# A change to a kernel

A Trainium2 kernel in raw Bass. Each change is traced through the code before it is run; then its result is given, and at the end why.

## The inputs

From the reference program:

~~~python
D_MODEL = 1024
BATCH = 1
SEQ = 1024
DEPTH = 2
DEC_BATCH = 8
DEC_SEQ = 1
PAST_LEN = 2048
PAGE_SIZE = 128
N_META = 16
QBLK = 128
N_BUCKETS = 32
MAX_DIST = 128
EPS = 1e-6
A_HEADS = 8
A_KV = 2
A_GROUP = A_HEADS // A_KV
A_DH = 64
A_DV = 2 * A_DH
A_WIDTH = A_HEADS * A_DV
B_HEADS = 4
B_DK = 128
B_DV = 128
B_WIDTH = B_HEADS * B_DV
B_QKV = 2 * B_HEADS * B_DK + B_WIDTH
CONV_W = 4
GDN_CHUNK = 64
C_HEADS = 8
C_KV = 2
C_GROUP = C_HEADS // C_KV
C_DH = 128
C_WIDTH = C_HEADS * C_DH
IDX_HEADS = 8
IDX_DIM = 64
TOPK_MAX = 256
N_BIAS_HEADS = A_HEADS
N_EVEN = (DEPTH + 1) // 2
N_ODD = DEPTH // 2
EVEN_COLS = (A_HEADS * 2 * A_DH, A_KV * 2 * A_DH, A_KV * A_DV, A_WIDTH, B_QKV, B_WIDTH, B_HEADS, B_HEADS)
ODD_COLS = (C_HEADS * C_DH, C_KV * C_DH, C_KV * C_DH, C_WIDTH, IDX_HEADS * IDX_DIM, IDX_DIM, IDX_HEADS)
kernel_name = 'hybrid_diffattn_gdn_dsa_step'
~~~

The reference program's inputs, by name, type and shape:

~~~text
x_prompt: float32 [1, 1024, 1024]
x_sample: float32 [8, 1, 1024]
cache_a_k: float32 [1, 160, 128, 2, 2, 64]
cache_a_v: float32 [1, 160, 128, 2, 128]
state_b_s: float32 [1, 8, 4, 128, 128]
state_b_conv: float32 [1, 8, 3, 1536]
cache_c_k: float32 [1, 160, 128, 2, 128]
cache_c_v: float32 [1, 160, 128, 2, 128]
cache_c_idx: float32 [1, 160, 128, 64]
page_table: int32 [8, 16]
meta: float32 [16, 1024]
bias_table: float32 [32, 8]
final_norm: float32 [1024]
norm_e: float32 [1, 1024]
w_in_e: float32 [1, 1024, 4616]
w_out_e: float32 [1, 1536, 1024]
lam_q1: float32 [1, 64]
lam_k1: float32 [1, 64]
lam_q2: float32 [1, 64]
lam_k2: float32 [1, 64]
subln_a: float32 [1, 128]
conv_b: float32 [1, 4, 1536]
a_log_b: float32 [1, 4]
dt_bias_b: float32 [1, 4]
norm_b: float32 [1, 128]
norm_o: float32 [1, 1024]
w_in_o: float32 [1, 1024, 3144]
w_out_o: float32 [1, 1024, 1024]
~~~

## The kernel

This version passes the check below. Parts that the changes do not touch are left out, as marked.

~~~python
from contextlib import ExitStack
import numpy as np
import concourse.bass as bass
import concourse.mybir as mybir
F32 = mybir.dt.float32
I32 = mybir.dt.int32
BF16 = mybir.dt.bfloat16
ALU = mybir.AluOpType
ACT = mybir.ActivationFunctionType
AX = mybir.AxisListType.X
P = 128
D = 1024
KC = D // P
N_META, SEQ, NB = 16, 1024, 8
L = N_META + SEQ
T = L + NB
FULL = L // P
TAIL = L - FULL * P
LAST = T - FULL * P
NT = FULL + 1
EPS = 1e-6
PAGE, N_PAGES = 128, 16
PAST = PAGE * N_PAGES
H, KV, G = 8, 2, 4
LAM_INIT = 0.8 - 0.6
B_H = 4
CONV = 4
TOPK = 256
NEG = -1e30
SAMPLE_ROW = 32
SLICES = [(0, 350), (350, 350), (700, 348)]
FAR = FULL * P + P - 1
# ... lines 33 to 47 left out
class Steps:
    def __init__(self, eng, sem, base=0):
        self.eng, self.sem, self.base, self.n = eng, sem, base, 0
    def after(self, ins):
        self.n += 1
        ins.then_inc(self.sem, 1)
        self.eng.wait_ge(self.sem, self.base + self.n)
# ... lines 55 to 58 left out
def front(nc, m, io, w, tok, next_load):
# ... lines 60 to 68 left out
    with ExitStack() as own:
        E = own.enter_context
        sb = lambda name, shape: E(nc.sbuf_tensor("fr_" + name, shape, F32))
# ... lines 72 to 77 left out
        s = {x: m.sem("fr_" + x) for x in names.split()}
# ... lines 79 to 314 left out
    rows = E(nc.sbuf_tensor(f"{tag}_rows", [P, 2, KC, P], F32)) if rows is None else rows
# ... lines 316 to 318 left out
        m.sem(f"{tag}_{x}") for x in ("rows", "product", "act_out", "dve_out"))
# ... lines 320 to 419 left out
        for part in parts:
# ... lines 421 to 469 left out
def feature_units(nc, m, w, first, dest, tag, w_in):
    tiles = dest.shape[1]
# ... lines 472 to 495 left out
def gate_programs(own, nc, m, io):
# ... lines 497 to 505 left out
    def load(sp):
# ... lines 507 to 510 left out
        sp.dma_start(m.gates[0:TAIL, FULL, :], m.tok[FULL * P:L, c0:c0 + 8]).then_inc(raw_in, 16)
# ... lines 512 to 525 left out
        steps = Steps(dve, step)
# ... lines 527 to 531 left out
        steps.after(nc.vector.scalar_tensor_tensor(out=x[:], in0=x[:], scalar=0.0, in1=e[:], op0=ALU.max,
                                                   op1=ALU.add))
        steps.after(nc.vector.scalar_tensor_tensor(out=m.gates[:, :, 0:4], in0=x[:], scalar=-1.0,
                                                   in1=head(rate[:]), op0=ALU.mult, op1=ALU.mult))
# ... lines 536 to 538 left out
def convolve_and_normalise(nc, m, io, w_in):
# ... lines 540 to 542 left out
    with ExitStack() as own:
# ... lines 544 to 548 left out
        ys = E(nc.sbuf_tensor("cv_ys", [P, 2, NF, NB], F32))
# ... lines 550 to 562 left out
        with nc.Block() as block:
# ... lines 564 to 621 left out
            def _(act):
# ... lines 623 to 628 left out
                nc.scalar.activation(m.mixT[:, :, L:T], ys[:, 0], ACT.Silu).then_inc(silued, 1)
                out = 0
                for f in range(NF):
                    act.wait_ge(conv_out, f + 1)
                    nc.scalar.activation(m.mixT[:, f, 0:L], y[:, f % 2], ACT.Silu).then_inc(silued, 1)
# ... lines 634 to 651 left out
            def _(dve):
# ... lines 653 to 658 left out
                for r in range(3):
                    steps.after(nc.vector.tensor_tensor(ys[:, 1], old[:, :, :, r], w(r), ALU.mult))
                    ins = nc.vector.tensor_tensor(ys[:, 0], ys[:, 0], ys[:, 1], ALU.add)
                    if r < 2:
                        steps.after(ins)
                ins.then_inc(sample_out, 1)
                dve.sem_inc(silued, 1)
                n0 = steps.n
                with dve.Fori(0, NF // 2) as i:
                    steps = Steps(dve, conv_step, 6 * i + n0)
                    for s in range(2):
# ... lines 670 to 674 left out
                        for k in range(1, CONV):
                            ins = nc.vector.scalar_tensor_tensor(out=y[:, s:s + 1, k:L], in0=x(0, L - k),
# ... lines 677 to 680 left out
                        ins.then_inc(conv_out, 1)
                dve.wait_ge(rooted, NS)
                nc.vector.reciprocal(root[:], root[:]).then_inc(inverse, 1)
                for j in range(NQK * NS):
                    n, (t0, tn) = j // NS, SLICES[j % NS]
                    dve.wait_ge(widened, j + 1)
                    part = m.mixT[:, n, t0:t0 + tn]
                    nc.vector.tensor_tensor(part, part, m.ps[:, WIDE[j % 2], 0:tn], ALU.mult).then_inc(scaled, 1)
                gates_dve(dve)
def delta_prompt(nc, m, io):
    HG = B_H // 2
    CHUNKS = [(c, c * P, P if c < FULL else TAIL) for c in range(NT)]
    with ExitStack() as own:
        E = own.enter_context
        sb = lambda name, shape: E(nc.sbuf_tensor("dp_" + name, shape, F32))
# ... lines 696 to 707 left out
        SUM, REST, TOTAL = 0, 1, 2
# ... lines 709 to 719 left out
        z = {x: m.sem("dp_" + x) for x in names.split()}
# ... lines 721 to 746 left out
        with nc.Block() as block:
# ... lines 748 to 808 left out
            def _(act):
# ... lines 810 to 815 left out
                def rows_of(c, C):
                    for g in both:
                        act.wait_ge(s[g]["turn_mm"], c + 1)
                        for h in range(HG):
# ... lines 820 to 823 left out
                            at = 4 + HG * g + h
# ... lines 825 to 1155 left out
class DeltaSamples:
    NS = NB * B_H
    SPREAD, OUT, SUMS, KS, GATE = (7, 6), 6, 7, 6, 7
    GATE_AT = 192
    def __init__(self, nc, m, io, E, wide, turned):
        sb = lambda name, shape: E(nc.sbuf_tensor("ds_" + name, shape, F32))
# ... lines 1162 to 1171 left out
        self.s = {x: m.sem("ds_" + x) for x in names.split()}
    def load(self, sp):
# ... lines 1174 to 1176 left out
        sp.dma_start(self.gate, m.tok[L:T, TOK_R:TOK_R + 512]).then_inc(s["in_"], 16)
# ... lines 1178 to 1191 left out
    def gates(self, pe):
        pe.wait_ge(self.s["rs_out"], 1)
        for h in range(B_H):
            at = self.GATE_AT + h * NB
# ... lines 1196 to 1223 left out
        V, m, s = self.nc.vector, self.m, self.s
        self.steps = steps = Steps(dve, s["own_step"])
# ... lines 1226 to 1233 left out
        V, s = self.nc.vector, self.s
# ... lines 1235 to 1242 left out
        V, m, s = self.nc.vector, self.m, self.s
# ... lines 1244 to 1257 left out
    def finish(self, dve):
        V, m, s, steps = self.nc.vector, self.m, self.s, self.steps
# ... lines 1260 to 1266 left out
        out = m.actT[:, H:H + B_H, L:T].rearrange("p h b -> p b h")
# ... lines 1268 to 1274 left out
def store_kv(sp, m, outs):
    for prompt, samples, rows in outs:
        sp.dma_start(prompt[0:FULL * P].rearrange("(t p) c -> p t c", p=P), rows[:, 0:FULL, :]).then_inc(m.s_out, 16)
        sp.dma_start(prompt[FULL * P:L], rows[0:TAIL, FULL, :]).then_inc(m.s_out, 16)
# ... lines 1279 to 1316 left out
def prompt_attention(nc, m, tok, diff, out_gain, outs):
    NC = 2 if diff else 1
    TURN = 2 if diff else 1
    tag = "aa" if diff else "ac"
    NEAR = 2 * P
    LATE = 6 if diff else 5
    with ExitStack() as own:
        E = own.enter_context
        sb = lambda name, shape: E(nc.sbuf_tensor(f"{tag}_{name}", shape, F32))
        bias = sb("bias", [P, H, NEAR])
        prob = sb("prob", [P, 2, NC, L])
        mix = sb("mix", [P, 2, L]) if diff else None
# ... lines 1329 to 1337 left out
        tiles = [] if diff else selected(m)
        if not diff:
            wmax = max(x.shape[-1] for x, _ in tiles)
            hits = E(nc.sbuf_tensor("ac_hits", [P, 2, wmax], BF16))
            equal, rank = sb("equal", [P, wmax]), sb("rank", [P, wmax])
            neg, count, left = sb("neg", [P, 1]), sb("count", [P, len(tiles)]), sb("left", [P, len(tiles)])
# ... lines 1344 to 1346 left out
        s = {x: m.sem(f"{tag}_{x}") for x in names.split()}
# ... lines 1348 to 1355 left out
        for n, (p, _) in enumerate(heads):
            for k, (w0, w1) in enumerate(chunks[n]):
# ... lines 1358 to 1367 left out
        def region(n, c, k, w0, w1):
            p = heads[n][0]
            bank = 2 * ((chunks_before[n] + k) % 2) + c if diff else p.regions[n % 2]
            at = bank * 512 - chunks[n][k][0]
            return m.ps[:].rearrange("p b c -> p (b c)")[0:p.R, at + w0:at + w1]
# ... lines 1373 to 1383 left out
        def marks_at(stage, first, count):
            at = {mark_head(j, first + k): (j, k) for j in range(len(tiles)) for k in range(count)}
            return lambda n: stage(*at[n]) if n in at else None
        with nc.Block() as block:
# ... lines 1388 to 1428 left out
            def _(pe):
# ... lines 1430 to 1435 left out
                def scores(n):
# ... lines 1437 to 1446 left out
                    for k, (w0, w1) in enumerate(chunks[n]):
# ... lines 1448 to 1450 left out
                        for c in range(NC):
                            half = slice(64 * c, 64 * c + 64)
# ... lines 1453 to 1497 left out
            def _(act):
                def exps(n):
                    p, h = heads[n]
                    for c in range(NC):
                        act.wait_ge(s["lowest"], NC * n + c + 1)
                        dst = prob[0:p.R, n % 2, c, 0:p.W]
                        nc.scalar.activation(dst, dst, ACT.Exp, scale=-1.0, bias=mx[0:p.R, n % 2, 2, c:c + 1],
                                             accum_out=den[0:p.R, n % 4, c:c + 1]).then_inc(s["exp_half"], 1)
                def copy_turned(n):
                    p, h = heads[n]
                    for k, (b0, bn) in enumerate(p.groups):
# ... lines 1509 to 1532 left out
                def restore(j, k=0):
                    x, rows = tiles[j]
                    nc.scalar.activation(x[0:rows], x[0:rows], ACT.Copy, scale=m.sign[0:rows, j:j + 1])\
                        .then_inc(s["restored"], 1)
                def write(j, k):
                    x, rows = tiles[j]
                    act.wait_ge(s["marked"], j + 1)
                    nc.scalar.activation(x[0:rows], hits[0:rows, j % 2, 0:x.shape[-1]], ACT.Identity, scale=-NEG,
# ... lines 1541 to 1547 left out
                pipeline(0, N, [(marks_at(lambda j, k: restore(j + 2) if j + 2 < len(tiles) else None, 6, 1), 0),
# ... lines 1549 to 1551 left out
            def _(dve):
# ... lines 1553 to 1556 left out
                def maxima(n):
                    p, h = heads[n]
                    near = max(0, p.q0 - P)
                    at = near - p.q0 + P
                    low = lambda j, c: mx[0:p.R, n % 2, j, c:c + 1]
                    out = lambda c, w0, w1: prob[0:p.R, n % 2, c, w0:w1]
                    bias_p = bias[0:p.R, h, at:at + p.W - near]
# ... lines 1564 to 1567 left out
                    if not diff and p.t >= 2:
# ... lines 1569 to 1571 left out
                        part = region(n, 0, 0, near, p.W)
                        nc.vector.tensor_tensor(part, part, bias_p, ALU.add).then_inc(s["near_out"], 1)
                        dve.wait_ge(s["near_out"], n - 2 * H + 1)
                        nc.vector.tensor_tensor_reduce(out=out(0, 0, p.W), in0=region(n, 0, 0, 0, p.W),
                                                       in1=m.chosen[p.t][0:p.R, 0:p.W], scale=-1.0, scalar=LOW,
                                                       op0=ALU.add, op1=ALU.min, accum_out=low(2, 0))\
                            .then_inc(s["lowest"], 1)
                        return
                    for k, (w0, w1) in enumerate(chunks[n]):
                        dve.wait_ge(s["scores_mm"], chunks_before[n] + k + 1)
                        far = min(w1, near)
                        for c in range(NC):
                            if far > w0:
                                if k:
                                    dve.wait_ge(s["far_out"], far_out[n, 0, c])
                                nc.vector.tensor_scalar(out(c, w0, far), region(n, c, k, w0, far), -1.0,
                                                        low(0, c) if k else LOW, ALU.mult, ALU.min,
                                                        accum_out=low(k, c)).then_inc(s["far_out"], 1)
                        if w1 < p.W:
                            continue
                        for c in range(NC):
# ... lines 1593 to 1595 left out
                            nc.vector.tensor_tensor_reduce(out=out(c, near, p.W), in0=region(n, c, k, near, p.W),
# ... lines 1597 to 1599 left out
                                                           accum_out=low(2, c)).then_inc(s["lowest"], 1)
# ... lines 1601 to 1617 left out
                def gated(p):
                    R, w = p.R, (slice(0, p.R), p.t % 2)
# ... lines 1620 to 1634 left out
                def mark(j, k):
                    x, rows = tiles[j]
                    w, done = x.shape[-1], MARK_OPS * j
                    G_, Q, K = hits[0:rows, j % 2, 0:w], equal[0:rows, 0:w], rank[0:rows, 0:w]
# ... lines 1639 to 1644 left out
                    elif k == 1:
                        V.tensor_scalar(G_, x[0:rows], t, None, ALU.is_gt, ALU.add, accum_out=count[0:rows, j:j + 1])\
                            .then_inc(s["mark_step"], 1)
                    elif k == 2:
                        dve.wait_ge(s["mark_step"], done + 2)
                        V.tensor_scalar(left[0:rows, j:j + 1], count[0:rows, j:j + 1], -1.0, float(TOPK), ALU.mult,
# ... lines 1651 to 1662 left out
class PageRing:
    QP = 4
    def __init__(self, m, cache_k, cache_v, slots, tag, per=N_PAGES):
# ... lines 1666 to 1674 left out
        self.split = N_PAGES // per
        self.k_units = 2 * (N_PAGES // self.QP) * self.split
        self.units = self.k_units + NB * self.split
    def page(self, eng, dst, cache, index, sem):
        at = eng.value_load(self.m.pages[0:1, index:index + 1], min_val=0, max_val=cache.shape[0] - 1)
        eng.dma_start(dst, cache[bass.ds(at, 1), :, :].rearrange("o t c -> t (o c)")).then_inc(sem, 16)
    def load_unit(self, eng, u, js, landed):
# ... lines 1682 to 1684 left out
        whole, first = u // self.split, self.per * (u % self.split)
        for k in js:
            dst, j = self.pages[:, slot, k, :], first + k
            if u < self.k_units:
                b, at = 2 * (j // self.QP) + whole % 2, self.QP * (whole // 2) + j % self.QP
                self.page(eng, dst, self.cache_k, b * N_PAGES + at, landed[slot])
            else:
                self.page(eng, dst, self.cache_v, whole * N_PAGES - self.k_units // self.split * N_PAGES + j,
# ... lines 1693 to 1697 left out
def last_tile_attention(nc, m, tok, diff, out_gain, ring, more=None):
    NC = 2 if diff else 1
    tag = "la" if diff else "lc"
    R, q0, W, NEAR = TAIL * G, FULL * P, L, P + TAIL
    SPANS = [(w, min(w + 512, W)) for w in range(0, W, 512)]
    PER = 5
    with ExitStack() as own:
        E = own.enter_context
        sb = lambda name, shape: E(nc.sbuf_tensor(f"{tag}_{name}", shape, F32))
# ... lines 1707 to 1714 left out
        s = {x: m.sem(f"{tag}_{x}") for x in names.split()}
        scores = lambda c, w0, w1: m.ps[:].rearrange("p b c -> p (b c)")[0:R, 3 * 512 * c + w0:3 * 512 * c + w1]
        by_head = lambda ap: ap.rearrange("p (r j) -> p j r", j=G)
        with nc.Block() as block:
            @block.sync
            def _(sp):
                sp.dma_start(sel[:], m.sel_tail).then_inc(s["sel_in"], 16)
                for r in range(TAIL):
                    rows = slice(r * G, r * G + G)
                    at = FAR - P - r
                    sp.dma_start(bias[rows], m.bias[:, at:at + NEAR].rearrange("(k j) e -> j k e", j=G))\
# ... lines 1726 to 1777 left out
            def _(act):
# ... lines 1779 to 1782 left out
                for n in range(KV):
                    for c in range(NC):
                        act.wait_ge(s["maxed"], NC * n + c + 1)
                        last = nc.scalar.activation(prob[:, c, :], scores(c, 0, W), ACT.Exp, bias=mx[:, c:c + 1],
                                                    accum_out=den[:, c:c + 1])
# ... lines 1788 to 1811 left out
            def _(dve):
# ... lines 1813 to 1818 left out
                for n in range(KV):
                    for c in range(NC):
                        k = NC * n + c + 1
                        dve.wait_ge(s["scores_mm"], k)
                        part = scores(c, W - NEAR, W)
                        V.tensor_tensor(part, part, bias[:, n, :], ALU.add).then_inc(s["near_out"], 1)
# ... lines 1825 to 1852 left out
def add_tail(nc, m, h, bank, step, step_sem):
    r = LAST
    for part in range(2):
        for j in range(2):
            row = 64 * part + 32 * j
            half = h[:, 512 * j:512 * j + 512]
            last = nc.vector.tensor_tensor(half, half, m.ps[row:row + r, bank + j, :], ALU.add)
            if part == 0:
# ... lines 1861 to 1863 left out
def project_tail(nc, m, wt, chunks, bank):
    half = chunks // 2
    for c in range(half):
        for side in range(2):
            for j in range(2):
                row, at = 64 * side + 32 * j, half * side + c
                last = nc.tensor.matmul(m.ps[row:row + LAST, bank + j, :], m.actT[:, at, FULL * P:FULL * P + LAST],
                                        wt(at)[:, j * 512:(j + 1) * 512], start=(c == 0), stop=(c == half - 1))
# ... lines 1872 to 1902 left out
def first_samples_and_middle(nc, m, io, tok, ring, w_in):
    CH, NC, RB, QP, COLS = 12, 2, 16, 4, 32
    RG, R, NO, PAIRS, RING = G * NC, NB * RB, NB * H, NB // 2, ring.slots
    K_UNITS, UNITS, N_PT = ring.k_units, ring.units, N_PAGES // QP
    BANK, OWN, GATES, TURN, FOLD, SUM, ROWS = 4, 6, 7, (6, 7), 6, 7, 2
# ... lines 1908 to 1911 left out
    with ExitStack() as own:
        E = own.enter_context
        sb = lambda name, shape: E(nc.sbuf_tensor(f"fm_{name}", shape, F32))
# ... lines 1915 to 1918 left out
        prob = sb("prob", [R, PAST + NB])
        probT, newT = sb("probT", [P, N_PAGES, NO]), sb("newT", [P, NO])
        part = sb("part", [P, 2, KV * P])
# ... lines 1922 to 1936 left out
        s = {x: m.sem("fm_" + x) for x in names.split()}
# ... lines 1938 to 1949 left out
        with nc.Block() as block:
            @block.sync
            def _(sp):
# ... lines 1953 to 1960 left out
                sp.dma_start(vnew[0:NB], tok[L:T, TOK_V:TOK_V + KV * P]).then_inc(s["small_in"], 16)
                sp.dma_start(gate[:], tok[L:T, TOK_G:TOK_G + D]).then_inc(s["small_in"], 16)
# ... lines 1963 to 2015 left out
                sp.dma_start(index[FULL * P:L, :], k_tok[0:TAIL, FULL, :]).then_inc(m.s_out, 16)
# ... lines 2017 to 2027 left out
            def _(pe):
                extra = dict(stop=True, skip_group_check=True)
# ... lines 2030 to 2055 left out
                def own_keys(_):
                    pe.wait_ge(s["small_in"], 16 * n_small)
                    nc.tensor.matmul(m.ps[0:R, 3, 512 - PAGE:512], sel_h[:], near[:, 0:PAGE], start=False, **extra)
                    nc.tensor.matmul(m.ps[0:R, OWN, 0:NB], sel_b[:], own_mask[:], start=True, stop=True)
                    nc.tensor.matmul(m.ps[0:R, OWN, 0:NB], sel_h[:], near[:, PAGE:PAGE + 1].to_broadcast([H, NB]),
                                     start=False, **extra)
                    for b in range(NB):
                        for g in range(KV):
                            row = COLS * (b // 2)
                            last = nc.tensor.matmul(m.ps[row:row + COLS, OWN, 0:NB], qz[:, KV * b + g, :],
                                                    m.kT[:, g, L:T], start=False, **extra)
                    last.then_inc(s["last_mm"], 1)
                    delta.gates(pe)
                    for n in range(H):
                        at = 64 + n * NB
                        last = nc.tensor.transpose(m.ps[:, GATES, at:at + NB], gate[:, n * P:(n + 1) * P],
                                                   m.ident[0:NB, 0:NB])
                    last.then_inc(s["gate_mm"], 1)
                def turn(j):
# ... lines 2075 to 2083 left out
                    else:
                        last = nc.tensor.transpose(m.ps[0:NB, TURN[j % 2], 0:R], prob[:, PAST:PAST + NB],
                                                   m.ident[0:R, 0:R])
                    last.then_inc(s["pt_mm"], 1)
                def values(v):
# ... lines 2089 to 2095 left out
                    quad = slice(COLS * (b // 4), COLS * (b // 4) + COLS)
# ... lines 2097 to 2105 left out
                def folded(b):
                    pe.wait_ge(s["part_out"], b + 1)
                    for g in range(KV):
                        at, col = b * H + g * G, b % 4 * H + g * G
                        last = nc.tensor.matmul(m.ps[:, FOLD, at:at + G], part[:, b % 2, g * P:(g + 1) * P],
                                                fold[:, col:col + G], start=True, stop=True)
# ... lines 2112 to 2116 left out
                def rows(t):
# ... lines 2118 to 2121 left out
                    for c in range(KC):
                        last = nc.tensor.transpose(m.ps[:, ROWS + c // 4, (c % 4) * P:(c % 4) * P + r],
# ... lines 2124 to 2153 left out
                for c in range(KC):
                    for k, (t0, tn) in enumerate(SLICES):
# ... lines 2156 to 2167 left out
                for t in range(NT):
                    r = tile_rows(t)
                    last = nc.tensor.transpose(m.ps[0:r, ROWS, 8 * t:8 * t + 8], wT[:, t * P:t * P + r],
# ... lines 2171 to 2173 left out
            def _(act):
# ... lines 2175 to 2178 left out
                def norm(t):
# ... lines 2180 to 2183 left out
                    nc.scalar.activation(scaled[0:r, t % 2], h[t][0:r], ACT.Square, accum_out=ss[0:r, t:t + 1])\
# ... lines 2185 to 2191 left out
                def exps(_):
                    act.wait_ge(s["maxed"], 1)
                    nc.scalar.activation(prob[:, 0:PAST], keys, ACT.Exp, bias=mx[:, 0:1], accum_out=den[:, 0:1])
                    nc.scalar.activation(prob[:, PAST:], m.ps[0:R, OWN, 0:NB], ACT.Exp, bias=mx[:, 0:1],
                                         accum_out=den[:, 1:2]).then_inc(s["exped"], 1)
# ... lines 2197 to 2216 left out
                for k, (t0, tn) in enumerate(SLICES):
                    nc.scalar.copy(wT[:, t0:t0 + tn], m.ps[32 * k:32 * k + 8, FOLD, 0:tn]).then_inc(s["w_out"], 1)
            @block.vector
            def _(dve):
# ... lines 2221 to 2226 left out
                for side in range(2):
                    for g in range(KV):
                        at = RB * side + RG * g
                        dst = qz5[:, :, side, g, at:at + RG].rearrange("p a (h c) -> p a h c", c=NC)
                        src = m.qT[:, G * g:G * g + G, L:T].rearrange("p h (a q) -> p a h q", q=2)[:, :, :, side]
# ... lines 2232 to 2236 left out
                def half(x):
# ... lines 2238 to 2240 left out
                    at = h[t][:, 512 * j:512 * j + 512]
                    V.tensor_tensor(at, at, m.ps[:, BANK + j, :], ALU.add).then_inc(s["added"], 1)
# ... lines 2243 to 2272 left out
                def parts(v):
# ... lines 2274 to 2279 left out
                    V.tensor_copy(part[:, b % 2, :], m.ps[:, b % 2, 0:KV * P]).then_inc(s["part_out"], 1)
# ... lines 2281 to 2284 left out
                def copy(t):
# ... lines 2286 to 2289 left out
                    src = m.ps[:, ROWS:ROWS + 2, :].rearrange("p a (b c) -> p (a b) c", c=P)[:, :, 0:r]
# ... lines 2291 to 2298 left out
                def rooted(_):
                    dve.wait_ge(s["rs_out"], 1)
                    steps.after(V.reciprocal(rs[:], rs[:]))
                    V.tensor_tensor(m.actT[:, 0:H, L:T].rearrange("p h b -> p b h"),
# ... lines 2303 to 2326 left out
                V.tensor_copy(m.w_tok[:, 0:FULL, :], m.ps[:, ROWS, 0:8 * FULL].rearrange("p (t c) -> p t c", c=8))
                V.tensor_copy(m.w_tok[0:LAST, FULL, :], m.ps[0:LAST, ROWS, 8 * FULL:8 * NT])
# ... lines 2329 to 2341 left out
def last_samples_and_ending(nc, m, io, tok, ring, w_in):
    CH, RB, QP, COLS = 8, 16, 4, 32
    R, NO, PAIRS, RING = NB * RB, NB * H, NB // 2, ring.slots
    K_UNITS, UNITS, N_PT = ring.k_units, ring.units, N_PAGES // QP
    BANK, OWN, GATES, TURN, FOLD = 4, 6, 7, (6, 7), 6
    order = last_order(K_UNITS, RING)
    with ExitStack() as own:
        E = own.enter_context
        sb = lambda name, shape: E(nc.sbuf_tensor(f"le_{name}", shape, F32))
        qz, vnew = sb("qz", [P, NB * KV, COLS]), sb("vnew", [P, KV * P])
        sel_b = sb("sel_b", [SAMPLE_ROW + NB, R])
        sel_h, fold = sb("sel_h", [H, R]), sb("fold", [P, COLS])
        near = sb("near", [H, PAGE + 1])
        prob = sb("prob", [R, PAST + NB])
# ... lines 2356 to 2361 left out
        part = m.chosen[FULL - 4][:, 0:2 * KV * P].rearrange("p (a c) -> p a c", a=2)
# ... lines 2363 to 2368 left out
        s = {x: m.sem("le_" + x) for x in names.split()}
# ... lines 2370 to 2377 left out
        with nc.Block() as block:
            @block.sync
            def _(sp):
# ... lines 2381 to 2384 left out
                for k in range(2):
                    c0 = TOK_G + 4 * P * k
                    sp.dma_start(gate[k], tok[L:T, c0:c0 + 4 * P]).then_inc(s["small_in"], 16)
# ... lines 2388 to 2428 left out
            def _(pe):
                extra = dict(stop=True, skip_group_check=True)
# ... lines 2431 to 2454 left out
                def own_keys(_):
                    pe.wait_ge(s["small_in"], 16 * (n_small))
                    nc.tensor.matmul(m.ps[0:R, 3, 512 - PAGE:512], sel_h[:], near[:, 0:PAGE], start=False, **extra)
                    for j in range(4):
                        nc.tensor.matmul(m.ps[0:R, j, :], sel_b[:], m.chosen_last[:, 512 * j:512 * j + 512],
                                         start=False, **extra)
                    nc.tensor.matmul(m.ps[0:R, OWN, 0:NB], sel_b[:], m.chosen_last[:, PAST:PAST + NB], start=True,
                                     stop=True)
                    nc.tensor.matmul(m.ps[0:R, OWN, 0:NB], sel_h[:], near[:, PAGE:PAGE + 1].to_broadcast([H, NB]),
                                     start=False, **extra)
                    for b in range(NB):
                        for g in range(KV):
                            row = COLS * (b // 2)
                            last = nc.tensor.matmul(m.ps[row:row + COLS, OWN, 0:NB], qz[:, KV * b + g, :],
                                                    m.kT[:, g, L:T], start=False, **extra)
# ... lines 2470 to 2474 left out
                def turn(j):
# ... lines 2476 to 2484 left out
                    else:
                        last = nc.tensor.transpose(m.ps[0:NB, TURN[j % 2], 0:R], prob[:, PAST:PAST + NB],
                                                   m.ident[0:R, 0:R])
                    last.then_inc(s["pt_mm"], 1)
                def values(b):
# ... lines 2490 to 2495 left out
                    quad = slice(COLS * (b // 4), COLS * (b // 4) + COLS)
# ... lines 2497 to 2503 left out
                def folded(b):
                    pe.wait_ge(s["part_out"], b + 1)
                    for g in range(KV):
                        at, col = b * H + g * G, b % 4 * H + g * G
                        last = nc.tensor.matmul(m.ps[:, FOLD, at:at + G], part[:, b % 2, g * P:(g + 1) * P],
                                                fold[:, col:col + G], start=True, stop=True)
# ... lines 2510 to 2517 left out
            def _(act):
# ... lines 2519 to 2521 left out
                def norm(t):
                    r = tile_rows(t)
                    act.wait_ge(s["added"], 2 * min(t, FULL - 1) + 2 + (t == FULL))
                    nc.scalar.activation(squares[0:r], h[0:r, t, :], ACT.Square, accum_out=ss[0:r, t:t + 1])\
# ... lines 2526 to 2529 left out
                def exps(_):
                    act.wait_ge(s["maxed"], 1)
                    nc.scalar.activation(prob[:, 0:PAST], keys, ACT.Exp, bias=mx[:, 0:1], accum_out=den[:, 0:1])
                    nc.scalar.activation(prob[:, PAST:], m.ps[0:R, OWN, 0:NB], ACT.Exp, bias=mx[:, 0:1],
                                         accum_out=den[:, 1:2]).then_inc(s["exped"], 1)
# ... lines 2535 to 2540 left out
            def _(dve):
# ... lines 2542 to 2547 left out
                for side in range(2):
                    for g in range(KV):
                        at = RB * side + G * g
                        src = m.qT[:, G * g:G * g + G, L:T].rearrange("p h (a q) -> p a h q", q=2)[:, :, :, side]
                        last = V.tensor_copy(qz5[:, :, side, g, at:at + G], src)
# ... lines 2553 to 2562 left out
                def half(x):
# ... lines 2564 to 2566 left out
                    at = h[:, t, 512 * j:512 * j + 512]
                    V.tensor_tensor(at, at, m.ps[:, BANK + j, :], ALU.add).then_inc(s["added"], 1)
# ... lines 2569 to 2591 left out
                def parts(b):
# ... lines 2593 to 2595 left out
                    V.tensor_copy(part[:, b % 2, :], m.ps[:, b % 4, 0:KV * P]).then_inc(s["part_out"], 1)
                def out(_):
                    dve.wait_ge(s["o_out"], 1)
                    dve.wait_ge(s["gate_out"], 1)
                    V.tensor_tensor(m.actT[:, 0:H, L:T].rearrange("p h b -> p b h"),
# ... lines 2601 to 2613 left out
def index_scores(nc, m, io):
    HI, PAIRS, COLS, RB = 8, NB // 2, 32, 16
    SP_PAGES, ACT_PAGES = range(0, 6), range(6, 11)
    POOL_PAGES = range(11, N_PAGES)
    with ExitStack() as own:
        E = own.enter_context
        sb = lambda name, shape: E(nc.sbuf_tensor("ix_" + name, shape, F32))
        w, causal = m.w_tok, sb("causal", [P, P])
        r = sb("relu", [P, 4, L])
# ... lines 2623 to 2625 left out
        relu = sb("relu_s", [P, PAST + NB])
        names = ("w_in dots relued w_scaled summed step cleared padded small_in pages_sp pages_act pages_pool "
                 "zeroed swapped qs_out wz_out dots_s relued_s summed_s")
        s = {x: m.sem("ix_" + x) for x in names.split()}
        tiles = [t for t in range(NT) if t * P >= TOPK]
        pairs = [(t, a) for t in tiles for a in range(HI // 2)]
        ci = io["cache_c_idx"]
        def shape(t):
# ... lines 2634 to 2638 left out
        def dots(n, parity, c, c1):
            R, W = shape(pairs[n][0])
            return m.ps[0:R, bank(n, parity) + c // 512, 0:c1 - c]
        def load_page(eng, p, q, j, sem):
            index = (2 * p + q) * N_PAGES + j
            at = eng.value_load(m.pages[0:1, index:index + 1], min_val=0, max_val=ci.shape[0] - 1)
            eng.dma_start(pages[64 * q:64 * q + 64, p, j, :],
                          ci[bass.ds(at, 1), :, :].rearrange("o d t -> d (o t)")).then_inc(sem, 16)
        with nc.Block() as block:
# ... lines 2648 to 2669 left out
            def _(pe):
                pe.wait_ge(s["small_in"], 16 * (3 + NB))
                nc.tensor.matmul(m.ps[:, 7, 0:4 * NB].rearrange("p (a b) -> p a b", b=NB), swap[:], m.qiT[:, :, L:T],
                                 start=True, stop=True).then_inc(s["swapped"], 1)
                for n, (t, a) in enumerate(pairs):
                    R, W = shape(t)
# ... lines 2676 to 2681 left out
                    for c in range(0, W, 512):
                        c1 = min(c + 512, W)
                        for parity in range(2):
                            rows = slice(64 * parity, 64 * parity + 64)
# ... lines 2686 to 2698 left out
                for p in range(PAIRS):
                    last = nc.tensor.matmul(m.ps[COLS * p:COLS * p + COLS, 7, 0:NB], qs[:, p, :], m.kiT[:, L:T],
# ... lines 2701 to 2709 left out
            def _(act):
                mine = [(p, q, j) for p in range(PAIRS) for q in range(2) for j in ACT_PAGES]
                assert len(mine) <= 2 * len(pairs)
                for n, (t, a) in enumerate(pairs):
                    R, W = shape(t)
                    act.wait_ge(s["dots"], n + 1)
                    for parity in range(2):
# ... lines 2717 to 2719 left out
                        at = bank(n, parity)
                        src = m.ps[0:R, at:at + (W + 511) // 512, :].rearrange("p a b -> p (a b)")[:, 0:W]
# ... lines 2722 to 2731 left out
            def _(dve):
                dve.memset(wcol[:], 0.0).then_inc(s["zeroed"], 1)
                dve.memset(qs[:], 0.0).then_inc(s["zeroed"], 1)
                for t in tiles:
                    R, W = shape(t)
                    if t == FULL:
                        dve.memset(m.chosen_last[:], 0.0).then_inc(s["padded"], 1)
                        dve.wait_ge(s["padded"], 1)
                        dve.memset(m.chosen_last[0:R, W:], -float(np.finfo(np.float32).max))
# ... lines 2741 to 2743 left out
                dve.wait_ge(s["zeroed"], 2)
                dve.wait_ge(s["swapped"], 1)
                for q in range(2):
                    rows = slice(64 * q, 64 * q + 64)
                    for parity in range(2):
                        own = m.qiT[rows, :, L:T] if parity == q else \
                            m.ps[rows, 7, 0:4 * NB].rearrange("p (a b) -> p a b", b=NB)
                        src = own.rearrange("p a (b q) -> p b a q", q=2)[:, :, :, q]
                        dst = qs[rows, :, RB * q:RB * q + HI].rearrange("p b (a x) -> p b a x", x=2)[:, :, :, parity]
                        last = nc.vector.tensor_copy(dst, src)
                last.then_inc(s["qs_out"], 1)
                nc.vector.tensor_scalar(wz[:], own16[:], wcol[:, 0:1], None, ALU.mult).then_inc(s["wz_out"], 1)
                for k, t in enumerate(tiles):
                    R, W = shape(t)
                    d = m.chosen[t][0:R, W - R:W]
                    if k == 0:
                        dve.wait_ge(s["w_in"], 16)
                        dve.wait_ge(s["small_in"], 16 * (3 + NB))
                        nc.vector.tensor_scalar(w[:, 0:FULL], w[:, 0:FULL], float(HI) ** -0.5, None, ALU.mult)
                        nc.vector.tensor_scalar(w[0:TAIL, FULL], w[0:TAIL, FULL], float(HI) ** -0.5, None, ALU.mult)\
                            .then_inc(s["w_scaled"], 1)
                        dve.wait_ge(s["w_scaled"], 1)
                    nc.vector.tensor_tensor(d, d, causal[0:R, 0:R], ALU.add).then_inc(s["step"], 1)
                dve.wait_ge(s["step"], len(tiles))
                for n, (t, a) in enumerate(pairs):
                    R, W = shape(t)
                    for parity in range(2):
                        head = 2 * n + parity
                        dve.wait_ge(s["relued"], head + 1)
                        if head:
                            dve.wait_ge(s["summed"], head)
                        nc.vector.scalar_tensor_tensor(out=m.chosen[t][0:R, :], in0=r[0:R, head % 4, 0:W],
                                                       scalar=w[0:R, t, 2 * a + parity:2 * a + parity + 1],
                                                       in1=m.chosen[t][0:R, :], op0=ALU.mult, op1=ALU.add)\
                            .then_inc(s["summed"], 1)
                for j in range(4):
                    dve.wait_ge(s["summed_s"], j + 1)
                    nc.vector.tensor_copy(m.chosen_s[:, 512 * j:512 * j + 512], m.ps[0:NB, (4, 5, 6, 0)[j], :])
                dve.wait_ge(s["summed_s"], 5)
                nc.vector.tensor_tensor(m.chosen_s[:, PAST:], m.ps[0:NB, 1, 0:NB], own_mask[:], ALU.add)
def selected(m):
    return [(m.chosen[t], P) for t in range(FULL) if t * P >= TOPK] + [(m.chosen_last, SAMPLE_ROW + NB)]
def choose(nc, m, io):
    tiles = selected(m)
    NTL = len(tiles)
    BITS = 31
    with ExitStack() as own:
        E = own.enter_context
        sb = lambda name, shape, dt=F32: E(nc.sbuf_tensor("ch_" + name, shape, dt))
        wmax = max(x.shape[-1] for x, _ in tiles)
# ... lines 2794 to 2799 stand in the diff
        bits_in, step, loop_step = (m.sem("ch_" + x) for x in ("bits_in", "step", "loop"))
        def load_bits(sp):
            sp.dma_start(bits[:], m.bits).then_inc(bits_in, 16)
            sp.dma_start(next_bits[:], m.next_bits).then_inc(bits_in, 16)
        def search(dve):
# ... lines 2805 to 2812 stand in the diff
                                            accum_out=count[0:r, j:j + 1]))
            steps.after(V.tensor_scalar(below[:], count[:], float(TOPK), None, ALU.is_lt))
            steps.after(V.tensor_scalar(sign[:], below[:], -2.0, 1.0, ALU.mult, ALU.add))
            steps.after(V.tensor_tensor(need[:], below[:], extra[:], ALU.mult))
            steps.after(V.tensor_scalar(need[:], need[:], float(TOPK), None, ALU.add))
# ... lines 2818 to 2831 stand in the diff
                                                     in1=flip[:], op0=ALU.bitwise_xor, op1=ALU.bitwise_xor))
                assert steps_i.n == LOOP
            V.tensor_tensor(thresh[:], cand[:].bitcast(F32), sign[:], ALU.mult)
        w = io["w_in_o"][0]
        f_load, f_pe, f_act, _, f_out = feature_programs(own, nc, m, w, [(0, H, m.qT)], "pf1", False, float(P) ** -0.5,
                                                          m.pf1_in)
        t_load, t_store, t_pe, t_act, t_turn, t_keys = token_programs(
            own, nc, m, w, GATE_COLS + KV_COLS, m.tok1, "ptg", False,
            m.kT.rearrange("p a b -> p (a b)")[:, 0:2 * KC * P].rearrange("p (s c n) -> p s c n", s=2, c=KC), m.kv_rows)
        def clear(dve):
            dve.memset(m.kv_rows[:, FULL, :], 0.0).then_inc(m.kv_cleared, 1)
        run(nc, [load_bits, t_load, f_load, t_store], [f_pe, f_out, t_pe, t_turn], [f_act, t_act, t_keys],
            [clear, search])
INPUTS = ['x_prompt', 'x_sample', 'cache_a_k', 'cache_a_v', 'state_b_s', 'state_b_conv', 'cache_c_k', 'cache_c_v',
          'cache_c_idx', 'page_table', 'meta', 'bias_table', 'final_norm', 'norm_e', 'w_in_e', 'w_out_e', 'lam_q1',
          'lam_k1', 'lam_q2', 'lam_k2', 'subln_a', 'conv_b', 'a_log_b', 'dt_bias_b', 'norm_b', 'norm_o', 'w_in_o',
          'w_out_o']
def buckets():
    d = FAR - np.arange(BIAS_W)
    n = np.maximum(d, 0)
    nf = np.maximum(n, 1).astype(np.float32)
    large = 16 + (np.log(nf / 16) / np.log(128 / 16) * 16).astype(np.int32)
    bucket = np.where(n < 16, n, np.minimum(large, 31))
    out = np.zeros((33, BIAS_W), np.float32)
    out[bucket, np.arange(BIAS_W)] = d >= 0
    out[32] = d < 0
    return out
def constants():
    i = np.arange(P)
    row, col = i[:, None], i[None, :]
    masks = [row <= col, row > col, row // 8 == col // 8]
    masks += [(row // (2 * b) == col // (2 * b)) & (row // b % 2 == 0) & (col // b % 2 == 1) for b in (8, 16, 32, 64)]
    return {"c_ident": np.eye(P, dtype=np.float32),
            "c_buckets": buckets(),
            "c_sel_b1": np.repeat(np.eye(SAMPLE_ROW + NB)[:, SAMPLE_ROW:], 2 * H, 1).astype(np.float32),
            "c_sel_b2": np.repeat(np.eye(NB), 2 * H, 1).astype(np.float32),
            "c_sel_h1": np.tile(np.eye(H, 2 * H), (1, NB)).astype(np.float32),
            "c_fold": np.tile(np.eye(32), (4, 1)).astype(np.float32),
            "c_sel_h2": np.tile(np.repeat(np.eye(H), 2, 1), (1, NB)).astype(np.float32),
            "c_own_mask": (NEG * (1 - np.eye(NB))).astype(np.float32),
            "c_causal": (NEG * (i[None, :] > i[:, None])).astype(np.float32),
            "c_bits": np.tile(2.0 ** (30 - np.arange(31)), (P, 1)).astype(np.float32),
            "c_next_bits": np.tile(np.array([1 << (29 - k) if k < 30 else 0 for k in range(31)]), (P, 1))
            .astype(np.int32),
            "c_sel_tail": np.repeat(np.eye(TAIL), G, 1).astype(np.float32),
            "c_pick": np.tile(np.eye(2 * B_H).reshape(1, -1), (P, 1)).astype(np.float32),
            "c_spread": (np.repeat(np.eye(2 * B_H), P, 1) * np.repeat([P ** -0.5, 1.0], B_H)[:, None])
            .astype(np.float32),
            "c_own16": (8 ** -0.5 * np.repeat(np.eye(NB), 16, 0)).astype(np.float32),
            "c_swap": np.roll(np.eye(P), 64, 0).astype(np.float32),
            "c_flip": np.eye(P, dtype=np.float32)[::-1].copy(),
            "c_parity": (i[:, None] % 2 == np.arange(2)).astype(np.float32),
            "c_halves": np.concatenate([i[:, None] // 64 == np.arange(2), np.ones((P, 1))], 1).astype(np.float32),
            "c_delta_masks": np.stack(masks, 1).astype(np.float32)}
OUTPUTS = {
    "y_prompt": (1, SEQ, D), "y_sample": (NB, 1, D),
    "pa_k": (1, 1, L, KV, 2, 64), "pa_v": (1, 1, L, KV, P), "pb_s": (1, 1, B_H, P, P), "pb_conv": (1, 1, 3, 1536),
    "pc_k": (1, 1, L, KV, P), "pc_v": (1, 1, L, KV, P), "pc_idx": (1, 1, L, 64),
# ... lines 2890 to 2894 left out
def build(nc, io):
    with ExitStack() as ctx:
# ... lines 2897 to 2909 left out
        dram = lambda name, shape: nc.dram_tensor(name, shape, F32, kind="Internal").ap()
# ... lines 2911 to 2921 left out
        m.pages = E(nc.sbuf_tensor("pages", [1, NB * N_PAGES], I32))
# ... lines 2923 to 2942 left out
        with ExitStack() as delta:
            m.mixT = delta.enter_context(nc.sbuf_tensor("b_qkvT", [P, 12, T], F32))
# ... lines 2945 to 2972 left out
        with ExitStack() as layer:
            E1 = layer.enter_context
            widths = {t: t * P + P for t in range(FULL) if t * P >= TOPK}
            m.chosen = {t: E1(nc.sbuf_tensor(f"c_chosen{t}", [P, w], F32)) for t, w in widths.items()}
            m.chosen_last = E1(nc.sbuf_tensor("c_chosen_last", [SAMPLE_ROW + NB, PAST + NB], F32))
            m.chosen[FULL] = m.chosen_last[0:TAIL, 0:L]
            m.chosen_s = m.chosen_last[SAMPLE_ROW:SAMPLE_ROW + NB, :]
# ... lines 2980 to 2994 left out
def keys_by_feature(cache):
    pages = np.asarray(cache)[0]
    pages = pages.reshape(pages.shape[0], PAGE, KV, P)
    return pages.transpose(0, 3, 2, 1).reshape(-1, P, KV * PAGE)
def lay_out(nc, inputs):
    aps, arrays = {}, {}
    consts = constants()
    inputs = {**inputs, "cache_a_k": keys_by_feature(inputs["cache_a_k"]),
              "cache_c_k": keys_by_feature(inputs["cache_c_k"]),
              "cache_c_idx": np.asarray(inputs["cache_c_idx"])[0].transpose(0, 2, 1)}
    for name in INPUTS + list(consts):
        a = np.ascontiguousarray(consts[name] if name in consts else inputs[name])
        arrays[name + "_dram"] = a
        aps[name] = nc.dram_tensor(name + "_dram", a.shape, mybir.dt.from_np(a.dtype), kind="ExternalInput").ap()
    for name, shape in OUTPUTS.items():
        aps[name] = nc.dram_tensor(name + "_dram", shape, F32, kind="ExternalOutput").ap()
# ... lines 3011 to 3019 left out
~~~

## The check

Each version is built for the chip and then run in the instruction-level simulator with its race detector on. The run must end, and the outputs must be finite and agree with the reference within bounds. A version can fail by a data race, a semaphore race, a deadlock, NaN or inf, wrong values, a read of memory that it has not written, or a refusal by the build. The simulator fills memory that was never written with NaN and refuses most reads of bytes that still belong to an earlier tile.

## Change 1, to the kernel above

~~~diff
--- before.py
+++ after.py
@@ -2794,6 +2794,8 @@
         hits = sb("hits", [P, wmax], BF16)
         count, need, below, extra = (sb(x, [P, NTL]) for x in ("count", "need", "below", "extra"))
         sign, thresh = m.sign, m.thresh
+        ROWS, OTHER, HALF, TAIL_HALF = SAMPLE_ROW + NB, 64, (PAST + NB) // 2, L // 2
+        split, part = sb("split", [OTHER + ROWS, HALF]), sb("part", [OTHER + ROWS, 1])
         cand, flip = sb("cand", [P, NTL], I32), sb("flip", [P, NTL], I32)
         bits = sb("bits", [P, BITS])
         next_bits = sb("next", [P, BITS], I32)
@@ -2805,8 +2807,11 @@
             steps = Steps(dve, step)
             V = nc.vector
             dve.memset(count[:], 0.0)
+            dve.memset(split[:], -float(np.finfo(np.float32).max))
             for j, (x, r) in enumerate(tiles):
-                dve.memset(extra[:, j:j + 1], float(x.shape[-1] + 1 - 2 * TOPK))
+                last = dve.memset(extra[:, j:j + 1], float(x.shape[-1] + 1 - 2 * TOPK))
+            steps.after(last)
+            dve.memset(extra[0:TAIL, NTL - 1:NTL], float(L + 1 - 2 * TOPK))
             steps.after(dve.memset(cand[:], 1 << (BITS - 1)))
             for j, (x, r) in enumerate(tiles):
                 steps.after(V.tensor_scalar(hits[0:r, 0:x.shape[-1]], x[0:r], 0.0, None, ALU.is_ge, ALU.add,
@@ -2818,14 +2823,25 @@
             for j, (x, r) in enumerate(tiles):
                 last = V.tensor_scalar(x[0:r], x[0:r], sign[0:r, j:j + 1], None, ALU.mult)
                 steps.after(last)
+            col = slice(NTL - 1, NTL)
+            for rows, n in ((slice(0, TAIL), TAIL_HALF), (slice(SAMPLE_ROW, ROWS), HALF)):
+                for k in range(2):
+                    at = slice(OTHER * k + rows.start, OTHER * k + rows.stop)
+                    last = V.tensor_copy(split[at, 0:n], m.chosen_last[rows, n * k:n * k + n])
+            steps.after(V.tensor_copy(need[OTHER:OTHER + ROWS, col], need[0:ROWS, col]))
             dve.wait_ge(bits_in, 32)
-            LOOP = NTL + 3
+            LOOP = NTL + 4
             with dve.Fori(0, BITS) as i:
                 steps_i = Steps(dve, loop_step, LOOP * i)
-                for j, (x, r) in enumerate(tiles):
+                steps_i.after(V.tensor_scalar(hits[0:OTHER + ROWS, 0:HALF], split[:], cand[0:OTHER + ROWS, col].bitcast(F32),
+                                              None, ALU.is_ge, ALU.add, accum_out=part[:]))
+                for j, (x, r) in enumerate(tiles[:-1]):
                     ins = V.tensor_scalar(hits[0:r, 0:x.shape[-1]], x[0:r], cand[0:r, j:j + 1].bitcast(F32), None,
                                           ALU.is_ge, ALU.add, accum_out=count[0:r, j:j + 1])
                     steps_i.after(ins)
+                for at in (slice(0, ROWS), slice(OTHER, OTHER + ROWS)):
+                    ins = V.tensor_tensor(count[at, col], part[0:ROWS], part[OTHER:OTHER + ROWS], ALU.add)
+                steps_i.after(ins)
                 steps_i.after(V.tensor_tensor(below[:], count[:], need[:], ALU.is_lt))
                 steps_i.after(V.tensor_scalar(flip[:], below[:], bits[:, bass.ds(i, 1)], None, ALU.mult))
                 steps_i.after(V.scalar_tensor_tensor(out=cand[:], in0=cand[:], scalar=next_bits[:, bass.ds(i, 1)],
~~~

### Trace

1. The diff, in order.
 - Constants and tiles: ROWS = 40, OTHER = 64, HALF = 2056 // 2 = 1028, TAIL_HALF = 520. New SBUF `split` [104, 1028] and `part` [104, 1], both F32.
 - Before the first count: a memset of `split`, a wait after the `extra` memsets, and an overwrite of `extra[0:16, 6]`.
 - After the sign multiply: four copies from `m.chosen_last` into `split`, and one copy of `need` column 6 from rows 0:40 to rows 64:104.
 - Loop: LOOP becomes NTL + 4. One count over `split` goes into `part`, the full-width count of the last tile goes away, and two `tensor_tensor` adds write column 6 of `count`.
 - No PSUM bank and no new semaphore is involved.

2. Tiles and step count. `selected` gives t = 2..7, six tiles, plus `chosen_last`, so NTL = 7. The old loop made 7 counts plus `below`, `flip` and `cand`, 10 = NTL + 3. The new loop makes 1 (`split`) + 6 (`tiles[:-1]`) + 1 (only the second add goes through `steps_i.after(ins)`) + 3 = 11 = NTL + 4. Trip 0 waits for 1..11, trip 15 for 166..176, trip 30 for 331..341. `assert steps_i.n == LOOP` holds, and the bases follow `LOOP * i`. No wait is short or unreachable.

3. First writes of `extra`. Does the overwrite of `extra[0:TAIL, NTL - 1:NTL]` race with the column memset? The last column memset is column 6, and `steps.after(last)` waits for exactly that one. The overwrite precedes `steps.after(dve.memset(cand...))`, and seven counts, each with a wait, lie between it and the read in `V.tensor_tensor(need[:], below[:], extra[:], ALU.mult)`. VectorE is a strict FIFO, per the Trainium skill's tensor engine page, but that alone does not make a same-engine read after write safe (VectorE page): it still needs a wait or an explicit drain. A wait is present here.

4. Contents of `split`. The memset fills all 104 rows with -max. The copies are:
 - rows 0:16, columns 0:520 from `chosen_last` columns 0:520;
 - rows 64:80, columns 0:520 from source columns 520:1040;
 - rows 32:40, columns 0:1028 from 0:1028;
 - rows 96:104 from 1028:2056.
 Starts 0, 32, 64 and 96 with at most 16 rows stay inside the partitions. The sources were last written by the sign multiply, and each multiply has its own `steps.after(last)`. The four copies carry no increment themselves, but the `need` copy follows on the same FIFO and is waited for, so an intervening completed instruction separates them from the loop's read. No row of `split` is unwritten.

5. Does the changed padding break the count for the 16 prompt rows? Formerly the row had 2056 columns, of which 1016 were -max padding. With sign +1 the padding is never counted and need is 256. With sign -1 the padding became +max and was always counted: real + 1016 against need 2056 + 1 - 256 = 1801, so real against 785. Now the padding in `split` is not flipped and never counted; with sign -1 need is 256 + (1040 + 1 - 512) = 785. The same test results. For sample rows, 2 × 1028 = 2056 columns and `extra` is unchanged. Values agree.

6. Rows 64:104 of `cand` column 6. They are the scalar operand for the second halves, so they must follow rows 0:40. Both start as 1 << 30. `need` is copied to them, and the second add writes `count[64:104, 6]` with the same sum, so `below`, `flip` and `cand` step identically. Rows 40:64 of `split` are all -max, and their `count` stays at the memset 0, which is finite and unused. `cand` rows 0:104 are written by the full-height memset.

7. Loop hazards. On trip 1, `part` is overwritten after the trip 0 adds, and the second add's wait covers them. `below` reads `count[0:40]` from the first add, with the second add complete in between. `hits[0:104, 0:1028]` is BF16 and fits in [128, 2056]. The following count rewrites `hits` after a wait. No unordered pair appears.

8. Operand legality of the adds: `V.tensor_tensor(count[at, col], part[0:ROWS], part[OTHER:OTHER + ROWS], ALU.add)`. `part` comes from `sb`, so both inputs are in SBUF. `in0` starts at partition 0 and `in1` at partition 64, quadrants 0 and 2. Is that legal? The Trainium skill's VectorE page says that the compiler back end compares the start partitions of SBUF inputs of `tensor_tensor` and refuses the instruction with NCC_IBIR297 when they differ. They differ by 64 on both adds, whatever the output's start. The visible cross-partition add in `add_tail` is different: `half` is in SBUF and `m.ps[row:row + r, ...]` in PSUM, so it has only one SBUF input.

9. Would these adds hang instead, if accepted? The first is an A in the VectorE page's terms. The second reads the same quadrant 2 through its second interface, but its output starts in quadrant 2 while the last output into SBUF started in quadrant 0, so it is held. The second add is then waited for by `steps_i.after(ins)`. The hang condition is not met, so the refusal is the finding and not a deadlock.

10. Single-input instructions with a shift. `V.tensor_copy(need[64:104, col], need[0:40, col])` and the `split` copies have one SBUF input each, so that comparison does not touch them. In the `split` count, the scalar `cand[0:104, col]` and `split` both start at partition 0. Per-partition growth is 4112 + 4 bytes before padding; the total cannot be formed because other allocations are left out.

11. Weighing. Counts, padding, ordering and step totals all close. The remaining fault is the pair of adds with SBUF inputs at partitions 0 and 64, met at build time and independent of schedule. The uncertainty is whether the build applies the back end's start-partition test; without it, everything traced would give right values. The forecast is a refusal by the build.

Verdict before the run: the build refuses it (chance of passing: 35 in 100).

### Result

The version passed the check.

## Why change 1 passed

A near version failed with a data race:

~~~text
RaceCondition: Single-core race (core 0)
WRITE(ch_extra) without proper synchronization with prior op WRITE(ch_extra) which is DVE instruction #1362, but this WRITE is only synchronized with DVE instructions through #1352.
Prior Instruction I-16534 : DVE Memset out=[dt.float32@ch_extra_set+6:[[7, 128], [1, 1]]] mode=Const constant=1153507328 
Current Instruction I-16535 : DVE Memset out=[dt.float32@ch_extra_set+6:[[7, 16], [1, 1]]] mode=Const constant=1141129216 
~~~

From that version to this one:

~~~diff
--- before.py
+++ after.py
@@ -2810,5 +2810,6 @@
             dve.memset(split[:], -float(np.finfo(np.float32).max))
             for j, (x, r) in enumerate(tiles):
-                dve.memset(extra[:, j:j + 1], float(x.shape[-1] + 1 - 2 * TOPK))
+                last = dve.memset(extra[:, j:j + 1], float(x.shape[-1] + 1 - 2 * TOPK))
+            steps.after(last)
             dve.memset(extra[0:TAIL, NTL - 1:NTL], float(L + 1 - 2 * TOPK))
             steps.after(dve.memset(cand[:], 1 << (BITS - 1)))
@@ -2827,5 +2828,5 @@
                 for k in range(2):
                     at = slice(OTHER * k + rows.start, OTHER * k + rows.stop)
-                    V.tensor_copy(split[at, 0:n], m.chosen_last[rows, n * k:n * k + n])
+                    last = V.tensor_copy(split[at, 0:n], m.chosen_last[rows, n * k:n * k + n])
             steps.after(V.tensor_copy(need[OTHER:OTHER + ROWS, col], need[0:ROWS, col]))
             dve.wait_ge(bits_in, 32)
~~~

The easiest place to break is the pair of writes to column 6 of `extra`. With NTL = 7, the last trip of the column loop writes 2056 + 1 - 512 = 1545 to 128 partitions, and the next memset writes 1040 + 1 - 512 = 529 to the first 16 of them. The result needs the second to land last.

`steps.after(last)` keeps this right: `last` is the memset of column 6, so DVE waits for that memset's own increment before issuing `dve.memset(extra[0:TAIL, NTL - 1:NTL], ...)`.

The near version lacks the line. Its message names both writes at `ch_extra_set+6`, 128 and 16 partitions; the constants 1153507328 and 1141129216 are the fp32 bits of 1545 and 529. The second was synchronized only through #1352, while the prior write is #1362. The message gives the deciding rule: DVE program order alone does not order two overlapping DVE writes. The VectorE page measures the related read-after-write hazard; whether this write pair goes wrong on a chip is not run.

The near diff's other edit, `last = V.tensor_copy(...)`, is inert, since no later line of `search` reads that `last`. The same wait also separates the `split` memset from its copies. In the loop, 1 + 6 + 1 + 3 = 11 increments match `LOOP = NTL + 4`.

The trace in hindsight. Step 8 went wrong. It took `V.tensor_tensor(count[at, col], part[0:ROWS], part[OTHER:OTHER + ROWS], ALU.add)`, with SBUF inputs at partitions 0 and 64, and assumed that this check's build applies the back end's NCC_IBIR297 test. The run passed, so the check did not refuse it. The VectorE page says that the back end does, but the result shows that this check's build, which builds for the chip, does not refuse these adds. Nothing printed shows that test in this build, and step 11 admitted the doubt yet still ranked refusal first.

Step 9's hang analysis stands: the second add's output starts in quadrant 2, the last in quadrant 0, so it is held.

Step 3 closed the real race correctly. Step 6 named rows 40:64 as filler but missed rows 16:32, which the copies also leave at -max. Their count is 0 and finite, and those rows are neither prompt tail nor samples.

To carry over. When a change overwrites part of a column that a memset on the same engine has just filled, check that a wait on that memset or on a later compute instruction of that engine, or an explicit drain, stands between the two. A back-end refusal named on a skill page should be weighed separately from what this check's build is known to enforce.
